# A change to a kernel

A Trainium2 kernel in raw Bass. Each change is traced through the code before it is run; then its result is given, and at the end why.

## The inputs

From the reference program:

~~~python
D_MODEL = 1024
BATCH = 1
SEQ = 512
DEPTH = 1
EPS = 1e-6
ROPE_THETA = 10000.0
NEG_INF = -1e30
SWA_HEADS = 8
SWA_KV_HEADS = 2
SWA_GROUP = SWA_HEADS // SWA_KV_HEADS
SWA_HEAD_DIM = 64
SWA_WINDOW = 128
SWA_BLOCK = 128
MLA_HEADS = 8
MLA_Q_RANK = 256
MLA_KV_RANK = 128
MLA_NOPE_DIM = 64
MLA_ROPE_DIM = 32
MLA_V_DIM = 64
MLA_QK_DIM = MLA_NOPE_DIM + MLA_ROPE_DIM
MLA_Q_BLOCK = 128
SWA_WIDTH = SWA_HEADS * SWA_HEAD_DIM
MLA_WIDTH = MLA_HEADS * MLA_V_DIM
MIX_WIDTH = SWA_WIDTH + MLA_WIDTH
IN_SIZES = (SWA_HEADS * SWA_HEAD_DIM,
            SWA_KV_HEADS * SWA_HEAD_DIM,
            SWA_KV_HEADS * SWA_HEAD_DIM,
            MLA_Q_RANK,
            MLA_KV_RANK,
            MLA_ROPE_DIM)
IN_WIDTH = int(sum(IN_SIZES))
IN_SPLITS = tuple(int(v) for v in np.cumsum(IN_SIZES)[:-1])
PEER_HEADS = 8
PEER_N_KEYS = 128
PEER_EXPERTS = PEER_N_KEYS * PEER_N_KEYS
PEER_QUERY_DIM = 256
PEER_HALF_DIM = PEER_QUERY_DIM // 2
PEER_TOPK = 16
PEER_TOKEN_BLOCK = 128
def setup_inputs(seed=0):
    out = dict(first_inputs(seed))
    for name, value in second_inputs(seed + 1).items():
        if name != "x":
            out[name + "_2"] = value
    return out
def setup_inputs(seed=0):
    import zlib
    import numpy as np
    out = dict(_drawn_inputs(seed))
    spreads = {}
    factors = {'b_ada': 2.761,
     'swa_sink': 8.0,
     'mla_q_norm': 8.0,
     'mla_kv_norm': 4.559,
     'out_norm_swa': 11.55,
     'out_norm_mla': 4.627,
     'final_norm': 2.718,
     'q_norm_g_2': 8.0,
     'k_norm_g_2': 8.0,
     'pool_b_2': 6.041,
     'pool_scale_2': 10.798,
     'norm2_g_2': 5.328}
    for name, (base, spread) in spreads.items():
        noise = np.random.default_rng([zlib.crc32(name.encode()), seed]).standard_normal(out[name].shape)
        drawn = base * np.exp(spread * noise) if base else spread * noise
        out[name] = __import__('jax').numpy.asarray(drawn.astype(out[name].dtype))
    for name, factor in factors.items():
        out[name] = (out[name] * factor).astype(out[name].dtype)
    return out
~~~

## The kernel

This version passes the check below. Parts that the changes do not touch are left out, as marked.

~~~python
from contextlib import ExitStack
import concourse.bass as bass
import numpy as np
from concourse import mybir
F32 = mybir.dt.float32
F32R = mybir.dt.float32r
U32 = mybir.dt.uint32
ALU = mybir.AluOpType
ACT = mybir.ActivationFunctionType
AX_X = mybir.AxisListType.X
P = 128
TOK = 512
TT = TOK // P
D = 1024
KD = D // P
EPS = 1e-6
# ... lines 17 to 19 left out
HD = 64
NH = 8
ROPE_D = 32
MLA_QK = HD + ROPE_D
SCALE = HD ** -0.5
MLA_SCALE = MLA_QK ** -0.5
NEG = -1e30
LOWEST = -3.0e38
TOPK = 16
NKEYS = 128
NPART = 16
# ... lines 31 to 37 stand in the diff
    return pe.matmul(out, w_lo, x_hi, start=False, stop=stop)
def keep_awake(pe, bank, ones, n):
    for _ in range(n):
        pe.matmul(bank[:, 0:P], ones, ones, start=True, stop=True)
class Stream:
    def __init__(self, nc, tag, ring, items, last_block):
        self.R, self.Q = 4, 2
        self.last_block = last_block
        self.raw, self.hi, self.lo = ring
        self.landed = [nc.alloc_semaphore(f"{tag}_landed{i}") for i in range(self.R)]
        self.hi_ready = nc.alloc_semaphore(tag + "_hi_ready")
        self.lo_ready = nc.alloc_semaphore(tag + "_lo_ready")
        self.projected = nc.alloc_semaphore(tag + "_projected")
        self.raw_used = nc.alloc_semaphore(tag + "_raw_used")
        self.pooled_used = nc.alloc_semaphore(tag + "_pooled_used")
        self.items = items
        self.where = []
        self.raws = []
        self.pooled = []
        for n, (kind, _, _) in enumerate(items):
            {"split": self.where, "raw": self.raws, "pooled": self.pooled}[kind].append(n)
    def wait_landed(self, eng, n):
        eng.wait_ge(self.landed[n % self.R], 16 * (n // self.R + 1))
    def wait_free(self, sp, old):
        if self.items[old][0] == "split":
            sp.wait_ge(self.lo_ready, self.where.index(old) + 1)
        elif self.items[old][0] == "raw":
            sp.wait_ge(self.raw_used, self.raws.index(old) + 1)
        else:
            sp.wait_ge(self.pooled_used, self.pooled.index(old) + 1)
# ... lines 68 to 71 left out
    def loads(self, sp, first=0, last=None):
        for n in range(first, len(self.items) if last is None else last):
            kind, src, width = self.items[n]
            if n >= self.R:
                self.wait_free(sp, n - self.R)
            sp.dma_start(self.raw[:, n % self.R, 0:width], src).then_inc(self.landed[n % self.R], 16)
# ... lines 78 to 96 left out
class Ahead:
    def __init__(self, nc, tag, ring, blocks):
        self.raw, self.hi, self.lo = ring
        self.blocks = blocks
        self.landed = [nc.alloc_semaphore(f"{tag}_landed{e}") for e in range(4)]
        self.hi_ready, self.lo_ready = nc.alloc_semaphore(tag + "_hi_ready"), nc.alloc_semaphore(tag + "_lo_ready")
        self.halves = 0
# ... lines 104 to 115 left out
class Third:
    def __init__(self, nc, tag, ring, s, n, landed, landings, projected, used):
        self.raw, self.hi, self.lo = ring
        self.s, self.n, self.landed, self.landings, self.projected, self.used = s, n, landed, landings, projected, used
        self.half_used, self.half_hi, self.half_lo = [nc.alloc_semaphore(f"{tag}_third_{x}") for x in ("used", "hi", "lo")]
# ... lines 121 to 151 left out
        mm = three_pass(pe, out, w_hi, w_lo, x_hi[:, k, :], x_lo[:, k, :], k == 0, k == nk - 1)
# ... lines 153 to 165 left out
class Norms:
    def __init__(self, ctx, nc, tag, bank, sq=None, rstd=None):
        self.sq = sq if sq is not None else ctx.enter_context(nc.sbuf_tensor(tag + "_sq", [P, 2, TOK], F32))
        self.rstd = rstd if rstd is not None else ctx.enter_context(nc.sbuf_tensor(tag + "_rstd", [P, 2, TOK], F32))
        self.bank = bank
        self.sq_ready = nc.alloc_semaphore(tag + "_sq_ready")
        self.summed = nc.alloc_semaphore(tag + "_summed")
        self.inv_ready = nc.alloc_semaphore(tag + "_inv_ready")
        self.rstd_ready = nc.alloc_semaphore(tag + "_rstd_ready")
        self.mean_ready = nc.alloc_semaphore(tag + "_mean_ready")
    def squares(self, act, first, sources, ready=None):
        for n, src in enumerate(sources, first):
            if n >= 2:
                act.wait_ge(self.summed, n - 1)
            if ready is not None:
                act.wait_ge(ready, n - first + 1)
            act.activation(self.sq[:, n % 2, :], src, ACT.Square).then_inc(self.sq_ready, 1)
    def sums(self, pe, ones, group, first, count):
        if group:
            pe.wait_ge(self.mean_ready, group)
        for n in range(first, first + count):
            pe.wait_ge(self.sq_ready, n + 1)
            pe.matmul(self.bank, ones, self.sq[:, n % 2, :], start=(n == first),
                      stop=(n == first + count - 1)).then_inc(self.summed, 1)
    def square_one(self, act, n, src, ready, value):
        if n >= 2:
            act.wait_ge(self.summed, n - 1)
        act.wait_ge(ready, value)
        act.activation(self.sq[:, n % 2, :], src, ACT.Square).then_inc(self.sq_ready, 1)
    def sum_one(self, pe, ones, n, count):
        pe.wait_ge(self.sq_ready, n + 1)
        pe.matmul(self.bank, ones, self.sq[:, n % 2, :], start=n == 0, stop=n == count - 1).then_inc(self.summed, 1)
    def load_root(self, act, ones):
        act.activation(self.sq[:, 1, 0:1], ones[:, 0:1], ACT.Sqrt)
    def inverse(self, dve, group, upto, width):
        r = self.rstd[:, group % 2, :]
        if upto:
            dve.wait_ge(self.summed, upto)
        dve.tensor_scalar(r, self.bank, 1.0 / width, EPS, ALU.mult, ALU.add).then_inc(self.mean_ready, 1)
        dve.wait_ge(self.mean_ready, group + 1)
        dve.reciprocal(r, r).then_inc(self.inv_ready, 1)
    def root(self, act, group):
        r = self.rstd[:, group % 2, :]
        act.wait_ge(self.inv_ready, group + 1)
        act.activation(r, r, ACT.Sqrt).then_inc(self.rstd_ready, 1)
class TokenNorm:
    def __init__(self, ctx, nc, tag, columns, bank, sq, diag, eps=EPS):
        self.columns, self.bank, self.sq, self.diag, self.eps = columns, bank, sq, diag, eps
        self.r = ctx.enter_context(nc.sbuf_tensor(tag + "_r", [P, TT], F32))
        sem = lambda n: nc.alloc_semaphore(tag + "_" + n)
        self.squared, self.added, self.summed, self.step = sem("squared"), sem("acc"), sem("summed"), sem("step")
        self.rooted, self.laid, self.spread_done = sem("rooted"), sem("laid"), sem("spread")
    def square(self, act, n, src, ready, value, scale=1.0):
        if n >= 2:
            act.wait_ge(self.added, n - 1)
        if ready is not None:
            act.wait_ge(ready, value)
        act.activation(self.sq[:, n % 2, :], src, ACT.Square, scale=scale).then_inc(self.squared, 1)
    def load_root(self, act, ones):
        act.activation(self.r[:, 0:1], ones[:, 0:1], ACT.Sqrt)
    def sum_into(self, pe, n, ones_column):
        pe.wait_ge(self.squared, n + 1)
        for t in range(TT):
            mm = pe.matmul(self.columns[:, t], self.sq[:, n % 2, t * P:t * P + P], ones_column, start=n == 0, stop=n == KD - 1)
        mm.then_inc(self.summed if n == KD - 1 else self.added, 1)
    def accumulate(self, dve, acc, n):
        dve.wait_ge(self.squared, n + 1)
        if n == 0:
            dve.tensor_copy(acc, self.sq[:, 0, :]).then_inc(self.added, 1)
        else:
            dve.wait_ge(self.added, n)
            dve.tensor_tensor(acc, acc, self.sq[:, n % 2, :], ALU.add).then_inc(self.added, 1)
    def sums(self, pe, acc, ones_column):
        pe.wait_ge(self.added, KD)
        for t in range(TT):
            mm = pe.matmul(self.columns[:, t], acc[:, t * P:t * P + P], ones_column, start=True, stop=True)
        mm.then_inc(self.summed, 1)
    def inverse(self, dve):
        dve.wait_ge(self.summed, 1)
        dve.tensor_scalar(self.r[:].unsqueeze(2), self.columns, 1.0 / D, self.eps, ALU.mult, ALU.add).then_inc(self.step, 1)
        dve.wait_ge(self.step, 1)
        dve.reciprocal(self.r[:], self.r[:]).then_inc(self.step, 1)
# ... lines 248 to 260 stand in the diff
        self.full = full if full is not None else ctx.enter_context(nc.sbuf_tensor(tag + "_full", [P, 2, TOK], F32))
        self.x_ready = nc.alloc_semaphore(tag + "_x_ready")
        self.full_ready = nc.alloc_semaphore(tag + "_full_ready")
        self.hi_done = nc.alloc_semaphore(tag + "_hi_done")
        self.lo_done = nc.alloc_semaphore(tag + "_lo_done")
    def dve(self, dve, first, x, rstd, gain, shift, hi, lo, blocks):
# ... lines 267 to 271 left out
        for n in range(first, first + blocks):
# ... lines 273 to 275 left out
            if rstd is None:
                src = x(k)
            else:
                src = self.x[:, n % 2, :]
                dve.tensor_tensor(src, x(k), rstd, ALU.mult).then_inc(self.x_ready, 1)
            dve.wait_ge(self.x_ready, n + 1)
            if shift is None:
                ins = dve.tensor_scalar(self.full[:, n % 2, :], src, gain(k), None, ALU.mult)
# ... lines 284 to 315 left out
class Rotation:
    def __init__(self, ctx, nc, tag, banks):
        self.banks = banks
        self.x = ctx.enter_context(nc.sbuf_tensor(tag + "_x", [P, 2, TOK], F32))
        self.t = ctx.enter_context(nc.sbuf_tensor(tag + "_t", [P, 2, 2, TOK], F32))
        self.paired = nc.alloc_semaphore(tag + "_paired")
        self.terms = nc.alloc_semaphore(tag + "_terms")
        self.done = nc.alloc_semaphore(tag + "_done")
    def pe(self, pe, n, pairing, ready, value):
# ... lines 325 to 327 left out
        pe.matmul(self.banks[n % 2], pairing, self.x[:, n % 2, :], start=True, stop=True).then_inc(self.paired, 1)
    def x_free(self, eng, n):
        if n >= 2:
            eng.wait_ge(self.paired, n - 1)
            eng.wait_ge(self.terms, 2 * (n - 2) + 1)
    def dve(self, dve, n, out, C, S, ready, value, rows=slice(0, P)):
# ... lines 334 to 338 left out
        dve.tensor_tensor(self.t[:, n % 2, 1, :], self.banks[n % 2], S, ALU.mult).then_inc(self.terms, 1)
        dve.wait_ge(self.terms, 2 * n + 2)
        dve.tensor_tensor(out, self.t[rows, n % 2, 0, :], self.t[rows, n % 2, 1, :], ALU.add).then_inc(self.done, 1)
    def dve_groups(self, dve, n, out, C, S, ready, value):
# ... lines 343 to 347 left out
        dve.tensor_tensor(self.t[:, n % 2, 1, :], self.banks[n % 2], S, ALU.mult).then_inc(self.terms, 1)
# ... lines 349 to 354 left out
class Attention:
    LAG = 2
    def __init__(self, ctx, nc, tag, ps, units, ident, prob, probT, outs, sinks, mask_ident=None):
        self.units, self.ident, self.outs, self.sinks = units, ident, outs, sinks
        self.prob, self.probT, self.mask_ident = prob, probT, mask_ident
        self.S = [ps[:, b, :] for b in (0, 1, 7)]
        self.PT = [ps[:, 2, :], ps[:, 3, :]]
        self.O = [ps[:, 4, :], ps[:, 5, :]]
        sb = lambda n, s: ctx.enter_context(nc.sbuf_tensor(f"{tag}_{n}", s, F32))
        sem = lambda n: nc.alloc_semaphore(f"{tag}_{n}")
        n = len(units)
        self.top, self.bias, self.sum, self.esink = sb("top", [P, n]), sb("bias", [P, n]), sb("sum", [P, n]), sb("esink", [P, n])
        self.scored, self.top_done = sem("scored"), sem("top_done")
        self.bias_done, self.exp_done, self.turned = sem("bias_done"), sem("exp_done"), sem("turned")
        self.kept_even, self.kept_odd = sem("kept_even"), sem("kept_odd")
        self.mixed, self.sink_less, self.sink_done, self.inv_step, self.out_done = (
            sem("mixed"), sem("sink_less"), sem("sink_done"), sem("inv_step"), sem("out_done"))
        self.n_sinks = sum(s is not None for s in sinks)
# ... lines 373 to 376 left out
    def pe(self, pe, beside=None):
        n = len(self.units)
        for i in range(n + self.LAG + 1):
            if i < n:
                q, k, _, _, _, mask = self.units[i]
# ... lines 382 to 409 left out
    def keep(self, eng, u):
# ... lines 411 to 414 left out
        dst, src = self.probT[u % len(self.probT)][:, 0:w], self.PT[u % 2][:, 0:w]
# ... lines 416 to 419 left out
    def dve(self, dve, beside=None):
        n = len(self.units)
        steps = sunk = 0
        for i in range(n + self.LAG + 1 + NH):
            if i < n:
                _, k, _, _, scale, _ = self.units[i]
# ... lines 426 to 463 left out
    def act(self, act, beside=None):
        n = len(self.units)
        sunk = 0
        for i in range(n + self.LAG):
            if i < n:
                _, k, _, _, scale, _ = self.units[i]
# ... lines 470 to 485 left out
class Turn:
    def __init__(self, ctx, nc, tag, banks, ident):
        self.banks, self.ident = banks, ident
        self.turned = nc.alloc_semaphore(tag + "_turned")
        self.hi_done = nc.alloc_semaphore(tag + "_hi_done")
        self.lo_done = nc.alloc_semaphore(tag + "_lo_done")
# ... lines 492 to 511 left out
TABS = {}
# ... lines 513 to 521 left out
def mixer1(nc, ps, ring, ahead, wide, xT, cols, mod, ident, ones, col, modc, xT_d, cols_d, sink_d, tabs_d, w_ada_d, w_in_d, w_q_up_d,
           w_kv_up_d, w_out_d):
    ADA_A = 2 * KD
    QLAT, KVLAT, KROPE, K, Q0, V, UPQ, UPK, UPV, OUT = 0, 2, 3, 4, 5, 9, 10, 18, 22, 26
# ... lines 526 to 538 left out
    ROOT_AT, SCALE_AT, SPLIT_AT = 46, [50, 52, 54, 56], [58, 61]
# ... lines 540 to 542 left out
    with nc.cleanup_on_exit(), ExitStack() as ctx:
        sb = lambda n, s, d=F32: ctx.enter_context(nc.sbuf_tensor("a_" + n, s, d))
        sem = lambda n: nc.alloc_semaphore("a_" + n)
        stream = Stream(nc, "a_w", ring, items, last_block)
        projected = stream.projected
        norms = Norms(ctx, nc, "a_norms", ps[:, 7, :])
        normed = Normed(ctx, nc, "a_normed")
        rotation = Rotation(ctx, nc, "a_rot", [ps[:, 2, :], ps[:, 3, :]])
# ... lines 551 to 554 left out
        tab = {n: sb(n, [P, TABS[n][1]]) for n in tables}
# ... lines 556 to 583 left out
        square = rotation.t[:, 1, 1, :]
        out_norms = TokenNorm(ctx, nc, "a_out", ps[:, 7, 0:TT].rearrange("p (t o) -> p t o", o=1), ps[:, 7, :], norms.sq, rotation.t[:, 0, :, :].rearrange("p a n -> p (a n)")[:, 0:TOK])
# ... lines 586 to 608 left out
        with nc.Block() as block:
            @block.sync
            def _(sp):
# ... lines 612 to 635 left out
            def _(pool):
# ... lines 637 to 655 left out
            def _(pe):
# ... lines 657 to 671 left out
                def bank(j):
# ... lines 673 to 706 left out
                for j in range(2, 10):
                    if j == 2:
                        third.pe(pe, bank(j), in_hi, in_lo, stream.lo_ready).then_inc(projected, 1)
                    else:
                        dense_block(pe, stream, j, bank(j), in_hi, in_lo).then_inc(projected, 1)
# ... lines 712 to 736 left out
                for i in range(4):
                    j = UPK + i
                    w_hi, w_lo = stream.weights(12, i * P, i * P + P)
                    three_pass(pe, bank(j), w_hi, w_lo, latn_hi[:, 2, :], latn_lo[:, 2, :], True, True).then_inc(projected, 1)
# ... lines 741 to 748 left out
                pe.wait_ge(rotation.done, 14)
# ... lines 750 to 775 left out
                for m in range(2, KD):
                    if m == 2:
                        third_out.pe(pe, bank(OUT + m), in_hi, in_lo, stream.lo_ready).then_inc(projected, 1)
                    else:
                        dense_block(pe, stream, OUT_SLOT + m, bank(OUT + m), in_hi, in_lo).then_inc(projected, 1)
                    ada(ADA_A + ADA_OUT + m - 2)
                ada(46)
                keep_awake(pe, ps[:, 4, :], ones[:], 10)
# ... lines 784 to 790 stand in the diff
                act.wait_ge(cols_in, 16)
                act.activation(cact[:], cols[:, COLS["c"]:COLS["c"] + KD], ACT.Silu).then_inc(silu_done, 1)
                def scale(b):
                    m = ADA_SCALED[b]
# ... lines 795 to 802 left out
                for k in range(KD):
                    act.activation(x_square(k), xT[:, k, :], ACT.Square).then_inc(norms.sq_ready, 1)
# ... lines 805 to 811 left out
                norms.root(act, 0)
# ... lines 813 to 815 left out
                for j in range(OUT):
                    act.wait_ge(projected, j + 1)
                    src = ps[:, j % 2, :]
# ... lines 819 to 838 left out
                    if j == UPK:
                        act.wait_ge(loaded, 16 * NLOADS)
                        act.activation(mask_r, tab["mask"][:], ACT.Copy)
                        act.activation(ident_r, ident[:], ACT.Copy).then_inc(rounded, 1)
# ... lines 843 to 853 left out
                    if j == Q0 + 1:
                        act.wait_ge(rotation.done, 1)
                        act.activation(kh[HD:MLA_QK, :, :], k_rope[HD:MLA_QK, :].rearrange("p (a n) -> p a n", a=1)
                                       .broadcast_to([ROPE_D, NH, TOK]), ACT.Copy).then_inc(shared, 1)
                def row_square(t):
# ... lines 859 to 861 left out
                    act.activation(square, o_tok[:, t // TT, t % TT, :], ACT.Square, accum_out=ss[:, t:t + 1]).then_inc(ss_ready, 1)
                def row_root(m):
                    act.wait_ge(ss_step, 2 * m + 2)
                    a = ss[:, m * TT:(m + 1) * TT]
                    act.activation(a, a, ACT.Sqrt).then_inc(root_done, 1)
# ... lines 867 to 896 left out
            def _(dve):
# ... lines 898 to 923 left out
                dve.tensor_tensor(mod[:, 0:ADA_A], ps[:, 6, 0:ADA_A], cols[:, 0:ADA_A], ALU.add).then_inc(mod_step, 1)
                dve.wait_ge(mod_step, 1)
                dve.tensor_scalar(mod[:, KD:2 * KD], mod[:, KD:2 * KD], 1.0, None, ALU.add).then_inc(mod_step, 1)
                dve.wait_ge(mod_step, 2)
                dve.wait_ge(norms.rstd_ready, 1)
# ... lines 929 to 936 left out
                dve.tensor_tensor(wide[:, 0:KD], fn, fn, ALU.mult).then_inc(wide_step, 1)
                dve.wait_ge(wide_step, 1)
                dve.tensor_scalar(wide[:, 0:KD], wide[:, 0:KD], EPS, None, ALU.add).then_inc(wide_step, 1)
                for j in range(OUT):
# ... lines 941 to 957 left out
                    if j == Q0 + 2:
                        dve.wait_ge(norms.rstd_ready, 2)
                        normed.dve(dve, KD, lambda k: lat[:, k, :], norms.rstd[:, 1, :], lambda k: col("mla_q_norm", k), None,
                                   latn_hi, latn_lo, 2)
                    if j == Q0 + 3:
                        dve.wait_ge(norms.rstd_ready, 3)
# ... lines 964 to 967 left out
                def row_inverse(m):
                    a = ss[:, m * TT:(m + 1) * TT]
                    dve.wait_ge(ss_ready, TT * (m + 1))
                    dve.tensor_scalar(a, a, 1.0 / TOK, EPS, ALU.mult, ALU.add).then_inc(ss_step, 1)
                    dve.wait_ge(ss_step, 2 * m + 1)
                    dve.reciprocal(a, a).then_inc(ss_step, 1)
# ... lines 974 to 986 left out
                turn.dve(dve, 0, in_lo[:, 0, :], in_hi[:, 0, :], col("out_norm", 0))
                turn.dve(dve, 1, in_lo[:, 1, :], in_hi[:, 1, :], col("out_norm", 1))
                for t in range(TT):
                    row_scale(1, t)
                for n in range(2, KD):
                    turn.dve(dve, n, in_lo[:, n, :], in_hi[:, n, :], col("out_norm", n))
                third_out.dve(dve, 0, stream.hi_ready, stream.lo_ready)
                dve.wait_ge(ada_done, ADA_OUT)
                dve.tensor_tensor(mod[:, ADA_A:ADA_A + ADA_OUT], ps[:, 6, ADA_A:ADA_A + ADA_OUT], cols[:, ADA_A:ADA_A + ADA_OUT], ALU.add).then_inc(mod_step, 1)
                dve.wait_ge(mod_step, 3)
                dve.tensor_scalar(mod[:, 4 * KD:5 * KD], mod[:, 4 * KD:5 * KD], 1.0, None, ALU.add).then_inc(mod_step, 1)
                dve.wait_ge(mod_step, 4)
                third_out.dve(dve, 1, stream.hi_ready, stream.lo_ready)
                for m in range(KD):
# ... lines 1001 to 1005 left out
                    dve.scalar_tensor_tensor(out=xT[:, m, :], in0=ps[:, m % 2, :], scalar=modc(2, m), in1=xT[:, m, :],
                                             op0=ALU.mult, op1=ALU.add).then_inc(added, 1)
                    if m:
                        out_norms.accumulate(dve, acc[:], m - 1)
# ... lines 1010 to 1016 stand in the diff
            U_d, V_d, w_in2_d, pool_w_d, w_out2_d, w_gu_d, w_down_d, out_d):
    G_d = nc.dram_tensor("gates", (P, NKEYS, 2 * P), F32, kind="Internal").ap()
    G_turned_d = nc.dram_tensor("turned_gates", (P, P // 32, NKEYS * 32), F32, kind="Internal").ap()
    A_d = nc.dram_tensor("activations", (P, NKEYS, 3 * P), F32, kind="Internal").ap()
    S_d = nc.dram_tensor("slot_activations", (NKEYS, P, P), F32, kind="Internal").ap()
    with ExitStack() as ctx:
        ps = ctx.enter_context(nc.psum_tensor("ps", [P, 8, TOK], F32))
        xT = ctx.enter_context(nc.sbuf_tensor("xT", [P, KD, TOK], F32))
        cols = ctx.enter_context(nc.sbuf_tensor("cols", [P, NCOLS], F32))
        mod = ctx.enter_context(nc.sbuf_tensor("mod", [P, 48], F32))
        ident = ctx.enter_context(nc.sbuf_tensor("ident", [P, P], F32))
        ones = ctx.enter_context(nc.sbuf_tensor("ones", [P, P], F32))
        wide = ctx.enter_context(nc.sbuf_tensor("wide", [P, 2 * KD], F32))
        ring = [ctx.enter_context(nc.sbuf_tensor("w_" + n, [P, r, SLOT], d)) for n, r, d in (("raw", 4, F32), ("hi", 2, F32R), ("lo", 2, F32R))]
        queries, second, gated = [Ahead(nc, n, ring, [w[e] for e in order])
                                  for n, w, order in (("queries", w_query_d, range(4)), ("second", w_in2_d, SECOND_ORDER[0:4]),
                                                      ("gated", w_gu_d, range(4)))]
        def col(name, k=0):
            return cols[:, COLS[name] + k:COLS[name] + k + 1]
        def modc(part, k):
            return mod[:, part * KD + k:part * KD + k + 1]
        mixer1(nc, ps, ring, queries, wide, xT, cols, mod, ident, ones, col, modc, xT_d, cols_d, sink_d, tabs_d, w_ada_d, w_in_d,
# ... lines 1039 to 1042 left out
def peer(nc, ps, ring, ahead, wide, xT, ident, ones, col, modc, w_query_d, keys_d, U_d, V_d, G_d, G_turned_d, A_d, S_d):
# ... lines 1044 to 1064 left out
    with nc.cleanup_on_exit(), ExitStack() as ctx:
        sb = lambda n, s, d=F32: ctx.enter_context(nc.sbuf_tensor("p_" + n, s, d))
        sem = lambda n: nc.alloc_semaphore("p_" + n)
# ... lines 1068 to 1111 left out
        keys_in, scored, picked, step = sem("keys_in"), sem("scored"), sem("picked"), sem("step")
        iota_done, less_done, exp_done, tok_done, turned, laid = (sem("iota_done"), sem("less_done"), sem("exp_done"),
# ... lines 1114 to 1125 left out
        out_norms = TokenNorm(ctx, nc, "p_out", ps[:, 7, 0:TT].rearrange("p (t o) -> p t o", o=1), ps[:, 7, :], hot[:, 0], hot[:, 1, 0, :],
# ... lines 1127 to 1136 left out
        with nc.Block() as block:
            @block.sync
            def _(sp):
# ... lines 1140 to 1201 left out
            def _(pool):
# ... lines 1203 to 1260 left out
            def _(pe):
# ... lines 1262 to 1298 left out
                def turn_y(c):
# ... lines 1300 to 1303 left out
                    pe.transpose(ps[:, c % 2, DTOK:TOK], y_tok[:, c * P:c * P + P], ident[:]).then_inc(summed_y, 1)
# ... lines 1305 to 1322 left out
                for x in range(3):
                    pe.transpose(ps[:, 4 + x, 0:P], tok[:, x, ST, :], ident[:]).then_inc(turned, 1)
                for t in range(FIRST - 2, FIRST):
                    tile(U0 + t, t)
                pe.wait_ge(laid, 3)
# ... lines 1328 to 1349 left out
                pe.wait_ge(y_dve, DT)
                for c in range(KD):
                    turn_y(c)
                    keep_awake(pe, ps[:, 6, :], ones[:], 3)
# ... lines 1354 to 1360 stand in the diff
                def split(n, r, landings):
                    act.wait_ge(landed[r], landings)
                    act.wait_ge(projected, n - 1)
                    act.activation(hi[:, r % 2, :], raw[:, r, :], ACT.Copy).then_inc(hi_ready, 1)
# ... lines 1365 to 1398 left out
                for t in range(2, FIRST):
# ... lines 1400 to 1404 left out
                    if t == FIRST - 2:
                        for x in range(3):
                            act.wait_ge(turned, x + 1)
                            act.activation(choice[x][:], ps[:, 4 + x, 0:P], ACT.Copy).then_inc(laid, 1)
# ... lines 1409 to 1461 left out
            def _(dve):
# ... lines 1463 to 1573 left out
                dve.wait_ge(laid, 3)
# ... lines 1575 to 1607 left out
                def slot(s):
# ... lines 1609 to 1617 left out
                    else:
                        dve.wait_ge(slot_done, s)
                        ins = dve.scalar_tensor_tensor(out=y_tok[:], in0=rows[:, s % AHEAD, :], scalar=slot_w[:, s:s + 1], in1=y_tok[:],
                                                       op0=ALU.mult, op1=ALU.add)
# ... lines 1622 to 1638 left out
                for m in range(KD):
                    dve.wait_ge(summed_y, m + 1)
                    dve.scalar_tensor_tensor(out=xT[:, m, :], in0=ps[:, m % 2, :], scalar=modc(5, m), in1=xT[:, m, :],
                                             op0=ALU.mult, op1=ALU.add).then_inc(fin_added, 1)
                    if m:
# ... lines 1644 to 1655 stand in the diff
    released = {j: s for s, j in enumerate(last_block)}
    PAD = max(POOL_WINDOWS) // 2
    LONG = TOK + 2 * PAD
    with nc.cleanup_on_exit(), ExitStack() as ctx:
        sb = lambda n, s, d=F32: ctx.enter_context(nc.sbuf_tensor("b_" + n, s, d))
        sem = lambda n: nc.alloc_semaphore("b_" + n)
        stream = Stream(nc, "b_w", ring, items, last_block)
        projected = stream.projected
        norms = Norms(ctx, nc, "b_norms", ps[:, 7, :])
        normed = Normed(ctx, nc, "b_normed")
        rotation = Rotation(ctx, nc, "b_rot", [ps[:, 2, :], ps[:, 3, :]])
        turn = Turn(ctx, nc, "b_turn", [ps[:, 2, :], ps[:, 3, :]], ident[:])
        in_hi, in_lo = sb("in_hi", [P, KD, TOK], F32R), sb("in_lo", [P, KD, TOK], F32R)
        tables = ["pair_ax", "ones_heads", "C_ax", "S_ax", "inv_cnt"]
        tab = {n: sb(n, [P, TABS[n][1]]) for n in tables}
        raw_qk = sb("raw_qk", [P, 2, TOK])
# ... lines 1672 to 1677 left out
        loaded, kept, head_normed, padded, pool_step = sem("loaded"), sem("kept"), sem("head_normed"), sem("padded"), sem("pool_step")
# ... lines 1679 to 1681 left out
        for h, t in SWA_UNITS:
            g = h // 4
            units.append((q_rot[:, h % 4, t * P:t * P + P], k_rot[:, g, :], lambda key, g=g: v[:, key, g * HD:g * HD + HD],
                          list(range(TT)), SCALE, None))
        buffers = ([normed.x[:, 0, :], normed.x[:, 1, :], rotation.t[:, 0, 0, :]],
                   [normed.full[:, 0, :], normed.full[:, 1, :], rotation.t[:, 0, 1, :]])
        outs = [o_tok[:, t, :].rearrange("p (h d) -> p h d", h=NH) for t in range(TT)]
        attention = Attention(ctx, nc, "b_att", ps, units, ident[:], *buffers, outs, [None] * TT)
        NLOADS = len(tables)
        mix = rotation.x
# ... lines 1692 to 1697 stand in the diff
        acc = rotation.t[:, 1, 1, :]
        x_final = sem("x_final")
        SQUARE_AT, ADD_AT, SUMS_AT, INVERSE_AT, ROOT_AT, DIAGONAL_AT, SPREAD_AT, SCALE_AT = 2, 4, 14, 15, 16, 18, 21, 23
        with nc.Block() as block:
            @block.sync
            def _(sp):
                for n in range(4):
                    sp.sem_inc(stream.landed[n], 16)
                for name, dst in tab.items():
# ... lines 1707 to 1712 left out
            def _(pe):
# ... lines 1714 to 1717 left out
                for j in range(2, 10):
# ... lines 1719 to 1721 left out
                    else:
                        dense_block(pe, stream, j, ps[:, j % 2, :], in_hi, in_lo).then_inc(projected, 1)
                    if j == V_AT + 1:
                        pe.wait_ge(kept, V_AT + 1)
# ... lines 1726 to 1734 stand in the diff
                pe.wait_ge(v_done, 1)
                pe.wait_ge(kept, POOL)
                pe.wait_ge(rotation.done, 5)
                def final_rows(i):
# ... lines 1739 to 1745 stand in the diff
                    j = POOL + g
                    pe.wait_ge(pool_lo_done, g + 1)
                    if g >= 2:
                        pe.wait_ge(mix_full, g - 1)
# ... lines 1750 to 1758 left out
                for m in range(KD):
                    if m >= 2:
                        pe.wait_ge(added, m - 1)
                    dense_block(pe, stream, 11 + m, ps[:, m % 2, :], in_hi, in_lo).then_inc(projected, 1)
# ... lines 1763 to 1769 stand in the diff
                pool.memset(u[:], 0.0).then_inc(padded, 1)
                steps = 0
                for g, w in enumerate(POOL_WINDOWS):
                    pool.wait_ge(kept, U_AT[g] + 1)
                    src, length, shift = u[:, g, :], LONG, 1
                    for s in range(g + 1):
                        length -= shift
                        dst = win[:, s % 2, 0:length]
                        pool.tensor_tensor(dst, src[:, 0:length], src[:, shift:shift + length], ALU.add).then_inc(pool_step, 1)
                        steps += 1
                        pool.wait_ge(pool_step, steps)
                        src, shift = win[:, s % 2, :], 2 * shift
                    first = PAD - w // 2
                    o = pooled[:, g, :]
                    pool.tensor_tensor(o, src[:, first:first + TOK], tab["inv_cnt"][:, g * TOK:(g + 1) * TOK], ALU.mult).then_inc(pool_step, 1)
# ... lines 1785 to 1788 left out
            def _(act):
# ... lines 1790 to 1794 left out
                for j in range(10):
                    act.wait_ge(projected, j + 1)
                    src = ps[:, j % 2, :]
                    if j in HEAD_AT:
                        n = HEAD_AT.index(j)
                        if n >= 2:
                            act.wait_ge(head_normed, n - 1)
                        act.activation(raw_qk[:, n % 2, :], src, ACT.Copy).then_inc(kept, 1)
# ... lines 1803 to 1815 stand in the diff
                def final_squares(i):
                    k = i - SQUARE_AT
                    if 0 <= k < KD:
                        final.square(act, k, xT[:, k, :], None, 0)
                    if i == ROOT_AT:
                        final.root(act)
# ... lines 1822 to 1829 left out
                for n in range(4):
                    act.wait_ge(turn.turned, n + 1)
                    act.activation(in_hi[:, n, :], turn.banks[n % 2], ACT.Copy).then_inc(turn.hi_done, 1)
                for m in range(KD):
                    stream.split_hi(act, 13 + m)
                    if m == 0:
                        out_norms.load_root(act, ones)
# ... lines 1837 to 1839 left out
                    out_norms.square(act, m, xT[:, m, :], added, m + 1)
                act.wait_ge(projected, OUT + KD)
                ahead.split_hi(act, 0)
                out_norms.root(act)
            @block.vector
            def _(dve):
                dve.sem_inc(stream.lo_ready, stream.Q)
                normed.dve_scaled(dve, lambda k: xT[:, k, :], ps[:, 7, :], lambda k: wide[:, KD + k:KD + k + 1], None, in_hi, in_lo)
                third.dve(dve, 0, stream.hi_ready, stream.lo_ready)
                third.dve(dve, 1, stream.hi_ready, stream.lo_ready)
                dve.wait_ge(loaded, 16 * NLOADS)
                def rotate(n):
                    if n == 0:
                        rotation.dve_groups(dve, n, [k_rot[:, 0, :], k_rot[:, 1, :]], tab["C_ax"][:], tab["S_ax"][:], head_normed, n + 1)
                    else:
                        rotation.dve(dve, n, q_rot[:, n - 1, :], tab["C_ax"][:], tab["S_ax"][:], head_normed, n + 1)
# ... lines 1856 to 1880 stand in the diff
                        dve.scalar_tensor_tensor(out=xT[:, k, :], in0=xT[:, k, :], scalar=col("final_norm", k), in1=ps[:, 6, :],
                                                 op0=ALU.mult, op1=ALU.mult).then_inc(x_final, 1)
                attention.dve(dve, final_x)
# ... lines 1884 to 1889 left out
                for g in range(4):
# ... lines 1891 to 1893 left out
                    dve.tensor_scalar(mix[:, g % 2, :], ps[:, g % 2, :], col("pool_b", g), col("pool_scale", g), ALU.add,
# ... lines 1895 to 1899 left out
                for n in range(4):
                    dve.wait_ge(turn.hi_done, n + 1)
                    dve.tensor_tensor(in_lo[:, n, :], turn.banks[n % 2], in_hi[:, n, :].bitcast(F32), ALU.subtract).then_inc(turn.lo_done, 1)
                dve.wait_ge(x_final, KD)
                for m in range(KD):
# ... lines 1905 to 1908 left out
                    dve.tensor_tensor(xT[:, m, :], ps[:, m % 2, :], xT[:, m, :], ALU.add).then_inc(added, 1)
                    if m:
                        out_norms.accumulate(dve, out_acc, m - 1)
# ... lines 1912 to 1918 stand in the diff
    PER_PART = [KD, KD, FB - 2 * KD]
    STEPS = FB // 2
    with nc.cleanup_on_exit(), ExitStack() as ctx:
        sb = lambda n, s, d=F32: ctx.enter_context(nc.sbuf_tensor("f_" + n, s, d))
        sem = lambda n: nc.alloc_semaphore("f_" + n)
# ... lines 1924 to 1931 left out
        summed, added, stored = sem("summed"), sem("added"), sem("stored")
# ... lines 1933 to 1936 left out
        with nc.Block() as block:
            @block.sync
            def _(sp):
# ... lines 1940 to 1955 left out
            def _(pe):
# ... lines 1957 to 1987 left out
            def _(act):
# ... lines 1989 to 2020 left out
            def _(dve):
# ... lines 2022 to 2092 left out
    K, M = w.shape
# ... lines 2094 to 2102 left out
                    ("q_gain", np.tile(a["q_norm_g_2"][0], 2)), ("k_gain", np.tile(a["k_norm_g_2"][0], 2)),
# ... lines 2104 to 2149 left out
~~~

## The check

Each version is built for the chip and then run in the instruction-level simulator with its race detector on. The run must end, and the outputs must be finite and agree with the reference within bounds. A version can fail by a data race, a semaphore race, a deadlock, NaN or inf, wrong values, a read of memory that it has not written, or a refusal by the build. The simulator fills memory that was never written with NaN and refuses most reads of bytes that still belong to an earlier tile.

## Change 1, to the kernel above

~~~diff
--- before.py
+++ after.py
@@ -31,7 +31,7 @@
 FF = 2816
 FB = FF // P
 POOL_WINDOWS = (2, 4, 8, 16)
-SECOND_ORDER = [0, 1, 6, 2, 7, 3, 5, 4, 8, 9]
+SECOND_ORDER = [0, 1, 6, 2, 3, 4, 5, 7, 8, 9]
 def three_pass(pe, out, w_hi, w_lo, x_hi, x_lo, start, stop):
     pe.matmul(out, w_hi, x_hi, start=start, stop=False)
     pe.matmul(out, w_hi, x_lo, start=False, stop=False)
@@ -248,13 +248,49 @@
     def root(self, act):
         act.wait_ge(self.step, 2)
         act.activation(self.r[:], self.r[:], ACT.Sqrt).then_inc(self.rooted, 1)
-    def diagonal(self, dve, ident):
-        dve.wait_ge(self.rooted, 1)
-        dve.tensor_tensor(self.diag.rearrange("p (t c) -> p t c", t=TT), ident.unsqueeze(1).broadcast_to([P, TT, P]),
-                          self.r[:].unsqueeze(2).broadcast_to([P, TT, P]), ALU.mult).then_inc(self.laid, 1)
-    def spread(self, pe, ones):
-        pe.wait_ge(self.laid, 1)
-        pe.matmul(self.bank, ones, self.diag, start=True, stop=True).then_inc(self.spread_done, 1)
+    def spread(self, pe, ident):
+        pe.wait_ge(self.rooted, 1)
+        for t in range(TT):
+            mm = pe.transpose(self.bank[:, t * P:t * P + P], self.r[:, t:t + 1].broadcast_to([P, P]), ident)
+        mm.then_inc(self.spread_done, 1)
+class HeadNorms:
+    def __init__(self, ctx, nc, tag, columns, banks, sq, ident):
+        self.columns, self.banks, self.sq, self.ident = columns, banks, sq, ident
+        self.r = ctx.enter_context(nc.sbuf_tensor(tag + "_r", [P, 2, 2 * TT], F32))
+        sem = lambda n: nc.alloc_semaphore(tag + "_" + n)
+        self.squared, self.summed, self.step, self.rooted, self.spread_done = (sem("squared"), sem("summed"), sem("step"), sem("rooted"),
+                                                                              sem("spread"))
+    def square(self, act, n, src):
+        if n >= 2:
+            act.wait_ge(self.summed, n - 1)
+        act.activation(self.sq[:, n % 2, :], src, ACT.Square).then_inc(self.squared, 1)
+    def sums(self, pe, n, pair_of_ones):
+        pe.wait_ge(self.squared, n + 1)
+        if n:
+            pe.wait_ge(self.step, 2 * n - 1)
+        for t in range(TT):
+            mm = pe.matmul(self.columns[:, 2 * t:2 * t + 2], self.sq[:, n % 2, t * P:t * P + P], pair_of_ones, start=True, stop=True)
+        mm.then_inc(self.summed, 1)
+    def inverse(self, dve, n):
+        r = self.r[:, n % 2, :]
+        dve.wait_ge(self.summed, n + 1)
+        if n >= 2:
+            dve.wait_ge(self.spread_done, n - 1)
+        dve.tensor_scalar(r, self.columns, 1.0 / HD, EPS, ALU.mult, ALU.add).then_inc(self.step, 1)
+        dve.wait_ge(self.step, 2 * n + 1)
+        dve.reciprocal(r, r).then_inc(self.step, 1)
+    def root(self, act, n):
+        r = self.r[:, n % 2, :]
+        act.wait_ge(self.step, 2 * n + 2)
+        act.activation(r, r, ACT.Sqrt).then_inc(self.rooted, 1)
+    def spread(self, pe, n, read):
+        pe.wait_ge(self.rooted, n + 1)
+        if n >= 2:
+            pe.wait_ge(read, n - 1)
+        r = self.r[:, n % 2, :].rearrange("p (t h) -> p t h", h=2)
+        for t in range(TT):
+            mm = pe.transpose(self.banks[n % 2][:, t * P:t * P + P], r[:, t, :].unsqueeze(2).broadcast_to([P, 2, HD]), self.ident)
+        mm.then_inc(self.spread_done, 1)
 class Normed:
     def __init__(self, ctx, nc, tag, x=None, full=None):
         self.x = x if x is not None else ctx.enter_context(nc.sbuf_tensor(tag + "_x", [P, 2, TOK], F32))
@@ -784,7 +820,7 @@
                 ada(47)
                 out_norms.sums(pe, acc[:], ones[:, 0:1])
                 keep_awake(pe, ps[:, 4, :], ones[:], 5)
-                out_norms.spread(pe, ones[:])
+                out_norms.spread(pe, ident[:])
                 keep_awake(pe, ps[:, 4, :], ones[:], 5)
             @block.scalar
             def _(act):
@@ -1010,7 +1046,6 @@
                 out_norms.accumulate(dve, acc[:], KD - 1)
                 ahead.split_lo(dve, 0)
                 out_norms.inverse(dve)
-                out_norms.diagonal(dve, ident[:])
                 dve.wait_ge(ada_done, len(ADA_POOL))
                 dve.tensor_tensor(mod[:, 40:48], ps[:, 6, 40:48], cols[:, 40:48], ALU.add).then_inc(mod_step, 1)
 def program(nc, xT_d, cols_d, sink_d, tabs_d, w_ada_d, w_in_d, w_q_up_d, w_kv_up_d, w_out_d, w_query_d, keys_d,
@@ -1354,7 +1389,7 @@
                 keep_awake(pe, ps[:, 6, :], ones[:], 6)
                 out_norms.sums(pe, acc, ones[:, 0:1])
                 keep_awake(pe, ps[:, 6, :], ones[:], 6)
-                out_norms.spread(pe, ones[:])
+                out_norms.spread(pe, ident[:])
                 keep_awake(pe, ps[:, 6, :], ones[:], 5)
             @block.scalar
             def _(act):
@@ -1644,12 +1679,11 @@
                         out_norms.accumulate(dve, acc, m - 1)
                 out_norms.accumulate(dve, acc, KD - 1)
                 out_norms.inverse(dve)
-                out_norms.diagonal(dve, ident[:])
                 ahead.split_lo(dve, 1)
 def mixer2(nc, ps, ring, ahead, wide, xT, ident, ones, col, tabs_d, w_in2_d, pool_w_d, w_out2_d):
     POOL, OUT = 10, 14
-    HEAD_AT, U_AT, V_AT = [0, 1, 3, 5, 7], [2, 4, 8, 9], 6
-    SUM_AT, PAIR_AT = [2, 3, 4, 6, 8], [4, 5, 6, 8, 9]
+    HEAD_AT, U_AT, V_AT = [0, 1, 3, 4, 5], [2, 7, 8, 9], 6
+    SUM_AT, LAY_AT, PAIR_AT = [2, 3, 4, 5, 6], [3, 4, 5, 6, 7], [4, 5, 6, 7, 8]
     items = [("split", w_in2_d[m], SLOT) for m in SECOND_ORDER] + [("split", pool_w_d, TOK)]
     items += [("split", w_out2_d[m], SLOT) for m in range(KD)]
     last_block = list(range(10)) + [POOL + 3] + [OUT + m for m in range(KD)]
@@ -1692,6 +1726,7 @@
         vT = normed.x[:, 0, :]
         v_turned, v_done = sem("v_turned"), sem("v_done")
         third = Third(nc, "b", ring, 2, 2, stream.landed[2], 16, projected, 1)
+        head_norms = HeadNorms(ctx, nc, "b_head", ps[:, 5, 0:2 * TT], [ps[:, 6, :], ps[:, 7, :]], norms.sq, ident[:])
         out_norms = TokenNorm(ctx, nc, "b_out", ps[:, 7, 0:TT].rearrange("p (t o) -> p t o", o=1), ps[:, 7, :], norms.sq, norms.rstd[:, 0, :])
         out_acc = norms.rstd[:, 1, :]
         final = TokenNorm(ctx, nc, "b_final", ps[:, 6, 0:TT].rearrange("p (t o) -> p t o", o=1), ps[:, 6, :], rotation.x, rotation.t[:, 1, 0, :])
@@ -1726,9 +1761,10 @@
                         for t in range(TT):
                             mm = pe.transpose(ps[:, 4, t * P:t * P + P], vT[:, t * P:t * P + P], ident[:])
                         mm.then_inc(v_turned, 1)
+                    if j in LAY_AT:
+                        head_norms.spread(pe, LAY_AT.index(j), head_normed)
                     if j in SUM_AT:
-                        n = SUM_AT.index(j)
-                        norms.sums(pe, tab["ones_heads"][:], n, n, 1)
+                        head_norms.sums(pe, SUM_AT.index(j), tab["ones_heads"][:, 0:P:HD])
                     if j in PAIR_AT:
                         n = PAIR_AT.index(j)
                         rotation.pe(pe, n, tab["pair_ax"][:], head_normed, n + 1)
@@ -1739,7 +1775,7 @@
                     if i == SUMS_AT:
                         final.sums(pe, acc[:], ones[:, 0:1])
                     if i == SPREAD_AT:
-                        final.spread(pe, ones[:])
+                        final.spread(pe, ident[:])
                 attention.pe(pe, final_rows)
                 pe.wait_ge(stream.lo_ready, 11)
                 for g in range(4):
@@ -1763,7 +1799,7 @@
                 keep_awake(pe, ps[:, 6, :], ones[:], 9)
                 out_norms.sums(pe, out_acc, ones[:, 0:1])
                 keep_awake(pe, ps[:, 6, :], ones[:], 5)
-                out_norms.spread(pe, ones[:])
+                out_norms.spread(pe, ident[:])
                 keep_awake(pe, ps[:, 6, :], ones[:], 5)
             @block.gpsimd
             def _(pool):
@@ -1803,13 +1839,13 @@
                         if j:
                             stream.split_hi(act, j + stream.Q)
                         act.wait_ge(kept, j + 1)
-                        norms.squares(act, n, [raw_qk[:, n % 2, :]])
+                        head_norms.square(act, n, raw_qk[:, n % 2, :])
                     else:
                         out = vT if j == V_AT else u[:, U_AT.index(j), PAD:PAD + TOK]
                         act.activation(out, src, ACT.Copy).then_inc(kept, 1)
                         stream.split_hi(act, j + stream.Q)
                     if j in SUM_AT:
-                        norms.root(act, SUM_AT.index(j))
+                        head_norms.root(act, SUM_AT.index(j))
                     if j == V_AT + 1:
                         act.wait_ge(v_turned, 1)
                         act.activation(v[:], ps[:, 4, :].rearrange("p (t c) -> p t c", t=TT), ACT.Copy).then_inc(v_done, 1)
@@ -1856,25 +1892,23 @@
                 for j in range(10):
                     if j:
                         stream.split_lo(dve, j + stream.Q)
+                    if j in LAY_AT:
+                        n = LAY_AT.index(j)
+                        rotation.x_free(dve, n)
+                        dve.wait_ge(head_norms.spread_done, n + 1)
+                        dve.scalar_tensor_tensor(out=rotation.x[:, n % 2, :], in0=raw_qk[:, n % 2, :],
+                                                 scalar=col("k_gain" if n == 0 else "q_gain"), in1=head_norms.banks[n % 2],
+                                                 op0=ALU.mult, op1=ALU.mult).then_inc(head_normed, 1)
                     if j in SUM_AT:
-                        norms.inverse(dve, SUM_AT.index(j), SUM_AT.index(j) + 1, HD)
+                        head_norms.inverse(dve, SUM_AT.index(j))
                     if j in PAIR_AT:
                         rotate(PAIR_AT.index(j))
-                    if j in SUM_AT:
-                        n = SUM_AT.index(j)
-                        dve.wait_ge(norms.rstd_ready, n + 1)
-                        rotation.x_free(dve, n)
-                        dve.scalar_tensor_tensor(out=rotation.x[:, n % 2, :], in0=raw_qk[:, n % 2, :],
-                                                 scalar=col("k_gain" if n == 0 else "q_gain"), in1=norms.rstd[:, n % 2, :],
-                                                 op0=ALU.mult, op1=ALU.mult).then_inc(head_normed, 1)
                 def final_x(i):
                     k = i - ADD_AT
                     if 0 <= k < KD:
                         final.accumulate(dve, acc[:], k)
                     if i == INVERSE_AT:
                         final.inverse(dve)
-                    if i == DIAGONAL_AT:
-                        final.diagonal(dve, ident[:])
                     k = i - SCALE_AT
                     if 0 <= k < KD:
                         dve.wait_ge(final.spread_done, 1)
@@ -1912,7 +1946,6 @@
                 out_norms.accumulate(dve, out_acc, KD - 1)
                 ahead.split_lo(dve, 0)
                 out_norms.inverse(dve)
-                out_norms.diagonal(dve, ident[:])
 def swiglu(nc, ps, ring, xT, ones, col, w_gu_d, w_down_d, out_d):
     RAW = 4
     PARTS = 3
~~~

### Trace

**Step 1, the hunks in order.**
- `SECOND_ORDER` becomes [0, 1, 6, 2, 3, 4, 5, 7, 8, 9].
- `TokenNorm` loses `diagonal`. `spread` becomes four PE transposes of a broadcast column of `r`, with `ident`.
- New class `HeadNorms`: `r` [128, 2, 8] and semaphores squared, summed, step, rooted, spread.
- mixer1, peer and mixer2: calls change to `spread(pe, ident[:])`, and the `diagonal` calls go.
- mixer2: `HEAD_AT` [0,1,3,4,5], `U_AT` [2,7,8,9], `SUM_AT` [2,3,4,5,6], new `LAY_AT` [3,4,5,6,7], `PAIR_AT` [4,5,6,7,8].
- mixer2: `head_norms` is made on bank 5 columns 0:8, banks 6 and 7, and `norms.sq`.
- PE: `head_norms.spread` at LAY_AT, then `sums` at SUM_AT.
- ACT: `head_norms.square` and `root`.
- DVE: the multiply into `rotation.x` moves from the end of a SUM_AT trip to LAY_AT, after `split_lo`.

**Step 2, block order.** By slot, the old heads at 0,1,3,5,7 were blocks 0,1,2,3,4. The new heads at 0,1,3,4,5 are blocks 0,1,2,3,4. V at slot 6 is block 5, and U at 2,7,8,9 is blocks 6,7,8,9. The prefetched `SECOND_ORDER[0:4]` is 0,1,6,2 both times. The mapping agrees.

**Step 3, TokenNorm.spread.** The removed `diagonal` held `dve.wait_ge(self.rooted, 1)`; `spread` now waits `rooted` 1 itself. The transpose of `r[:, t]` broadcast to [128, 128] gives out[m, tok] = r[tok, t], which is what ones times the diagonal gave. Operands are fp32 in SBUF and output is 128 fp32 columns of one PSUM bank, four times, filling 2 KiB. The columns lie in the same bank, but `inverse` read them before `step` 2, which precedes `rooted`. No conflict of PE with DVE remains.

**Step 4, HeadNorms arithmetic.** `sums` uses `ones_heads[:, 0:P:HD]`, columns 0 and 64, giving [tok, 2] per t. The table's contents are left out; the name and its former use as the 128-wide head sum fit one column per head. `spread` views `r` as (t h) and broadcasts h over 64, so output row h*64+d holds r[tok, h]. Each `start=True` clears written-bits of bank 5, not data, and nothing accumulates. The stationary operand has two free dims, 2 by 64, with step 0 inside; the Trainium skill does not say that the builder's transpose rejects it, so this stays a small unknown.

**Step 5, HeadNorms buffers.** `sums(n)` waits `step` 2n-1, which is `tensor_scalar` of n-1, the only reader of bank 5. `inverse(n)` waits `spread_done` n-1, so transposes of n-2 have left `r[n%2]`. `spread(n)` waits `head_normed` n-1, so the DVE read of that bank for n-2 is complete. The multiply takes one PSUM tensor input, legal for VectorE. Bank 7's earlier read in `dve_scaled` feeds `in_hi`/`in_lo`, which the projections consume, so its reuse follows by dependency. Attention's later use of 5 and 7 stands behind `pe.wait_ge(rotation.done, 5)`.

**Step 6, is `head_normed` still early enough for ACT?** ACT, trip j with j in HEAD_AT, does: `act.wait_ge(projected, j + 1)`; `if n >= 2: act.wait_ge(head_normed, n - 1)`; the copy to `raw_qk`; `if j: stream.split_hi(act, j + stream.Q)`. Now n=2 falls at j=3 as before, so ACT stops at `head_normed` >= 1 before `split_hi` of item 3+2=5.

In the old DVE loop, head 0's multiply stood at the end of trip j=2 (SUM_AT[0]), ahead of trip 3's `split_lo`. In the new loop it stands in trip j=3 (LAY_AT[0]), after `stream.split_lo(dve, j + stream.Q)`, item 5.

**Step 7, trips 0 to 3 by hand.**
- j=0: ACT keeps head 0 and makes `squared` 1. Item 2 belongs to `third`.
- j=1: ACT keeps head 1, splits hi of item 3, and makes `squared` 2. DVE splits lo of item 3.
- j=2: ACT keeps U, splits hi of item 4. PE `sums(0)` makes `summed` 1. DVE splits lo of item 4 and runs `inverse(0)`, `step` 2. ACT `root(0)` makes `rooted` 1.
- j=3: PE projects block 3 from item 3, `projected` 4, then `spread(0)` makes `spread_done` 1. ACT passes `projected` 4 and stands at `head_normed` >= 1, with the value 0. DVE enters `split_lo(dve, 5)`.

**Step 8, can `split_lo(5)` run without `split_hi(5)`?** The bodies of the Stream split methods are left out. The low part is the raw weight minus its rounded high part, the pattern printed for `Turn` (`wait_ge(turn.hi_done, n + 1)`, then subtract `in_hi`). Item 5's high part is made only by ACT's call with argument 5, at j=3. The printed seeds do not supply it: `dve.sem_inc(stream.lo_ready, stream.Q)` counts the two blocks split ahead, and `landed` is for raw data. `third` covers item 2. So a low split that is correct must wait for ACT's item 5.

DVE therefore waits for ACT's hi of item 5; ACT waits for `head_normed` 1; the only increment of it is DVE's own multiply, behind that split in its in-order queue. The cycle closes.

**Step 9, could another engine break it?** PE's `spread(0)` has already run, and PE goes on at most to `sums(1)` and to a projection of item 4. Neither increments `head_normed` or `hi_ready`. No schedule helps, since both queues are FIFO. The next trips have the same shape: n=3 at j=4 needs `head_normed` 2, now at DVE j=4 after `split_lo(6)`.

**Step 10, remaining places.** Rotation at PAIR_AT follows LAY_AT by one trip, and `x_free(2)` at DVE j=5 needs `paired` 1 from PE j=4 and terms from DVE j=4, so it is satisfiable. V's turn at j=7 keeps its waits. `final` loses `diagonal`, while `rooted` now gates PE before SPREAD_AT 21; root is at 16.

**Step 11, weighing.** The values and bank orders trace well. The finding is a circular wait in mixer2 at j=3, between `act.wait_ge(head_normed, 1)` ahead of `split_hi(5)` and `split_lo(5)` ahead of the multiply. It is the same on every schedule, and rests only on the low split waiting for the high one. The forecast is that the run stops there; a refusal of the two-dimensional broadcast transpose is the lesser possibility.

Verdict before the run: it deadlocks (chance of passing: 5 in 100).

### Result

The version was refused by the build.

~~~text
AssertionError: matmul: the stationary operand (lhsT) lowers to [[16, 128], [1, 2], [0, 64]], which must be a [K, M] pattern with exactly one free dimension (got 3 dims including the partition dim); slice or rearrange lhsT so its free dims merge (the compiler back end: "RHS AP can only have one free dimension")
  line 1076, in program: mixer2(nc, ps, ring, gated, wide, xT, ident, ones, col, tabs_d, w_in2_d, pool_w_d, w_out2_d)
  line 1747, in mixer2: @block.tensor
  line 1765, in _: head_norms.spread(pe, LAY_AT.index(j), head_normed)
  line 292, in spread: mm = pe.transpose(self.banks[n % 2][:, t * P:t * P + P], r[:, t, :].unsqueeze(2).broadcast_to([P, 2, HD]), self.ident)
~~~

## Trying a fix

The message refuses the operand of `pe.transpose` in `HeadNorms.spread`: [[16, 128], [1, 2], [0, 64]]. Partition step 16 is the 2 * 8 values of `r`; then come the two heads of one t at step 1 and `broadcast_to([P, 2, HD])` at step 0. Steps 1 and 0 cannot merge, so two free dims remain. Change 1 added that line. `TokenNorm.spread` broadcasts a single column and got past this point. A repair needs one free dim per transpose, with each head's 64 rows still filled: one transpose per head into its half of the partitions keeps the compact `r`. The build stop also hides the circular wait that steps 6 to 9 derive, so the multiply must precede `split_lo` in a DVE trip.

~~~diff
--- before.py
+++ after.py
@@ -288,7 +288,8 @@
         if n >= 2:
             pe.wait_ge(read, n - 1)
-        r = self.r[:, n % 2, :].rearrange("p (t h) -> p t h", h=2)
         for t in range(TT):
-            mm = pe.transpose(self.banks[n % 2][:, t * P:t * P + P], r[:, t, :].unsqueeze(2).broadcast_to([P, 2, HD]), self.ident)
+            for h in range(2):
+                mm = pe.transpose(self.banks[n % 2][h * HD:h * HD + HD, t * P:t * P + P],
+                                  self.r[:, n % 2, 2 * t + h:2 * t + h + 1].broadcast_to([P, HD]), self.ident)
         mm.then_inc(self.spread_done, 1)
 class Normed:
@@ -1891,6 +1892,4 @@
                         rotation.dve(dve, n, q_rot[:, n - 1, :], tab["C_ax"][:], tab["S_ax"][:], head_normed, n + 1)
                 for j in range(10):
-                    if j:
-                        stream.split_lo(dve, j + stream.Q)
                     if j in LAY_AT:
                         n = LAY_AT.index(j)
@@ -1900,4 +1899,6 @@
                                                  scalar=col("k_gain" if n == 0 else "q_gain"), in1=head_norms.banks[n % 2],
                                                  op0=ALU.mult, op1=ALU.mult).then_inc(head_normed, 1)
+                    if j:
+                        stream.split_lo(dve, j + stream.Q)
                     if j in SUM_AT:
                         head_norms.inverse(dve, SUM_AT.index(j))
~~~

Each stationary operand becomes 128 partitions by 64 elements at step 0, one free dim, and the outputs start at partitions 0 and 64, both legal column tiles. With the multiply first, `head_normed` 1 needs only `spread_done` 1, which PE reaches without item 5, so ACT can make that high part. Traced by hand, trips 3 to 8 all advance. The remaining risks are the builder's handling of an output at partition 64 and the left-out lines; both look small. Chance of passing: 82 in 100.

The patched version was refused by the build.

~~~text
DOES NOT COMPILE: (Matmult: I-10791)Source Kernel "kernel:"File "kernel.py",line 292 [INTERNAL_ERROR] [NCC_IBIR151] PSUM partition on transpose matrix multiplication outputs must be 0, got partition 64 instead!
[cut]
~~~

### A second try, on top of the first

The first fault is gone: no operand shape is refused now. The first patch fell short in its choice of instruction. Line 292 is still the `pe.transpose` of `HeadNorms.spread`, and the message demands output partition 0 of a transpose and got 64. That 64 is `h * HD` at h = 1, which the first patch brought in. The restriction names transposes. `three_pass` and the sums use plain matmuls, and the Trainium skill's TensorE page lets a matmul's output start partition choose the column tile, 64 included. A plain matmul of the same stationary column with `ident` gives out[d, tok] = sum over k of r[k] * ident[k, tok] = r[tok], the same value. The repair must keep both halves, so only the instruction changes. The other printed transposes start at partition 0. The reordering in DVE stays.

~~~diff
--- before.py
+++ after.py
@@ -290,6 +290,6 @@
         for t in range(TT):
             for h in range(2):
-                mm = pe.transpose(self.banks[n % 2][h * HD:h * HD + HD, t * P:t * P + P],
-                                  self.r[:, n % 2, 2 * t + h:2 * t + h + 1].broadcast_to([P, HD]), self.ident)
+                mm = pe.matmul(self.banks[n % 2][h * HD:h * HD + HD, t * P:t * P + P],
+                               self.r[:, n % 2, 2 * t + h:2 * t + h + 1].broadcast_to([P, HD]), self.ident, start=True, stop=True)
         mm.then_inc(self.spread_done, 1)
 class Normed:
~~~

A plain fp32 matmul is not held to partition 0, and M = 64 at partition 64 covers two whole quadrants. Each `start=True` clears bits, not data, and nothing accumulates, so all eight pieces stand when `spread_done` rises on the last. The products with one and zero keep `r`. The new risk is a further build rule for outputs at 64; beyond it, the deadlock cure has not yet been run. Both count as moderate. Chance of passing: 83 in 100.

The patched version passed the check.

The run confirms that the build takes both head halves and that the check passes; the patched version was not run on a chip. The patch cures the fault, with eight matmuls for four transposes. The first forecast called both halves "legal column tiles"; for a transpose partition 64 was not. The reordering, untested alone, rests on left-out split bodies and puts `split_lo` behind the wait for `spread_done`. "must precede" is too strong: ACT's `split_hi` could move ahead.

## Why change 1 failed

One build rule refused change 1: a stationary operand has exactly one free dimension. A second refused only the first patch: a PE transpose writes PSUM from partition 0. Both come from the messages. Here the two free dimensions do not merge: the head step is 1 and the broadcast step inside it is 0. A plain matmul was accepted in the upper half of the partitions.

Before the change, `norms.sums` used the whole `ones_heads` table, 128 dense columns, as its stationary operand, and its output covered all partitions. Neither rule was touched. The multiply stood at the end of DVE trip 2, ahead of the next `split_lo`.

On a chip. The build refuses this version, so no program exists and nothing reaches a chip.

The trace in hindsight. Step 4 went wrong. It wrote out the operand, "two free dims, 2 by 64, with step 0 inside", and then set it aside as "a small unknown". The steps 1 and 0 were already in the printed expression, and they cannot merge into one; a builder's operand check is met before any semaphore wait. Step 11 repeated the ranking by calling a refusal "the lesser possibility".

Steps 6 to 9 name a second fault. That deadlock was never run, because both failing versions stopped at the build and the reordering was already in the first patch. Its counts agree with the printed loops, and it is likely real if `split_lo` waits for `split_hi`. The patched version does not have it, since `stream.split_lo(dve, j + stream.Q)` now follows the multiply.

To carry over. When a change feeds a new view, broadcast or not, to the stationary side of a PE transpose or matmul, write out its [step, count] pairs and check that the free dimensions merge into one; check also that a transpose's output starts at PSUM partition 0. A build refusal found this way ranks ahead of any deadlock.
